# A change to a kernel

A Trainium2 kernel in raw Bass. Each change is traced through the code before it is run; then its result is given, and at the end why.

## The inputs

From the reference program:

~~~python
D_MODEL = 1024
BATCH = 1
SEQ = 256
DEPTH = 1
DEC_BATCH = 8
DEC_SEQ = 8
PAST_LEN = 1024
PAGE_SIZE = 128
GLA_HEADS = 4
GLA_DK = D_MODEL // 2 // GLA_HEADS
GLA_DV = D_MODEL // GLA_HEADS
GLA_LOWRANK = 16
GLA_GATE_NORM = 16.0
GLA_CHUNK = 16
MOBA_HEADS = 8
MOBA_HD = 64
MOBA_BLOCK = 256
MOBA_TOPK = 3
MOBA_QCHUNK = 16
ROPE_THETA = 10000.0
N_EXPERTS = 32
TOP_K = 4
D_FF = D_MODEL
SWIGLU_LIMIT = 7.0
SWIGLU_ALPHA = 1.702
MOE_BLOCK = 128
EPS = 1e-6
GLA_KW = GLA_HEADS * GLA_DK
GLA_VW = GLA_HEADS * GLA_DV
MOBA_W = MOBA_HEADS * MOBA_HD
IN_SPLITS = (GLA_KW, GLA_KW, GLA_VW, GLA_VW, GLA_LOWRANK, MOBA_W, MOBA_W, MOBA_W, D_MODEL, D_MODEL)
IN_WIDTH = 2 * GLA_KW + 2 * GLA_VW + GLA_LOWRANK + 3 * MOBA_W + 2 * D_MODEL
kernel_name = 'hybrid_gla_moba_moe_decode_step'
_drawn_inputs = setup_inputs
def setup_inputs(seed: int = 0) -> dict:
    key = jax.random.key(seed)
    ks = jax.random.split(key, 32)
    n_pages = PAST_LEN // PAGE_SIZE
    n_used = DEC_BATCH * n_pages
    n_pool = n_used + (n_used + 3) // 4
    def nrm(k, shape, scale):
        return jax.random.normal(k, shape, jnp.float32) * scale
    D = D_MODEL
    return {
        'x_prompt': nrm(ks[0], (BATCH, SEQ, D), 1.0),
        'x_sample': nrm(ks[1], (DEC_BATCH, DEC_SEQ, D), 1.0),
        'cache_k': nrm(ks[2], (DEPTH, n_pool, PAGE_SIZE, MOBA_HEADS, MOBA_HD), 1.0),
        'cache_v': nrm(ks[3], (DEPTH, n_pool, PAGE_SIZE, MOBA_HEADS, MOBA_HD), 1.0),
        'state_gla': nrm(ks[4], (DEPTH, DEC_BATCH, GLA_HEADS, GLA_DK, GLA_DV), 1.0),
        'page_table': jax.random.permutation(ks[5], n_pool)[:n_used].reshape(DEC_BATCH, n_pages).astype(jnp.int32),
        'c_prompt': nrm(ks[6], (BATCH, D), 1.0),
        'c_sample': nrm(ks[7], (DEC_BATCH, D), 1.0),
        'w_ada': nrm(ks[8], (DEPTH, D, 6 * D), D ** -0.5),
        'b_ada': nrm(ks[9], (DEPTH, 6 * D), 0.01),
        'g_norm1': 1.0 + nrm(ks[10], (DEPTH, D), 0.02),
        'w_in': nrm(ks[11], (DEPTH, D, IN_WIDTH), D ** -0.5),
        'w_gla_a2': nrm(ks[12], (DEPTH, GLA_LOWRANK, GLA_KW), GLA_LOWRANK ** -0.5),
        'b_gla_a2': nrm(ks[13], (DEPTH, GLA_KW), 0.1),
        'g_gla_head': 1.0 + nrm(ks[14], (DEPTH, GLA_DV), 0.02),
        'w_proj_gla': nrm(ks[15], (DEPTH, GLA_VW, D), GLA_VW ** -0.5),
        'w_proj_moba': nrm(ks[16], (DEPTH, MOBA_W, D), MOBA_W ** -0.5),
        'w_out': nrm(ks[17], (DEPTH, D, D), D ** -0.5),
        'g_norm2': 1.0 + nrm(ks[18], (DEPTH, D), 0.02),
        'w_router': nrm(ks[19], (DEPTH, D, N_EXPERTS), D ** -0.5),
        'b_router': nrm(ks[20], (DEPTH, N_EXPERTS), 0.01),
        'w_gate_up': nrm(ks[21], (DEPTH, N_EXPERTS, D, 2 * D_FF), D ** -0.5),
        'b_gate_up': nrm(ks[22], (DEPTH, N_EXPERTS, 2 * D_FF), 0.01),
        'w_down': nrm(ks[23], (DEPTH, N_EXPERTS, D_FF, D), D_FF ** -0.5),
        'b_down': nrm(ks[24], (DEPTH, N_EXPERTS, D), 0.01),
        'g_final': 1.0 + nrm(ks[25], (D,), 0.02),
    }
def setup_inputs(seed=0):
    import zlib
    import numpy as np
    out = dict(_drawn_inputs(seed))
    spreads = {}
    factors = {'g_norm1': 2.721,
     'g_gla_head': 3.607,
     'b_gate_up': 38.225,
     'b_down': 55.177,
     'g_final': 7.639,
     'g_norm2': 3.526,
     'b_router': 6.247}
    for name, (base, spread) in spreads.items():
        noise = np.random.default_rng([zlib.crc32(name.encode()), seed]).standard_normal(out[name].shape)
        drawn = base * np.exp(spread * noise) if base else spread * noise
        out[name] = __import__('jax').numpy.asarray(drawn.astype(out[name].dtype))
    for name, factor in factors.items():
        out[name] = (out[name] * factor).astype(out[name].dtype)
    return out
~~~

## The kernel

This version passes the check below. Parts that the changes do not touch are left out, as marked.

~~~python
from contextlib import ExitStack
import concourse.bass as bass
from concourse import mybir
F32 = mybir.dt.float32
I32 = mybir.dt.int32
U32 = mybir.dt.uint32
ACT = mybir.ActivationFunctionType
ALU = mybir.AluOpType
AX = mybir.AxisListType.X
P = 128
D = 1024
KD = D // P
NP_TOK, NB, LS = 256, 8, 8
NS_TOK = NB * LS
T = NP_TOK + NS_TOK
TILES = ((0, 128), (128, 128), (256, 64))
GH, DK, DV = 4, 128, 256
CH = 16
MH, HD = 8, 64
PAIRS = MH // 2
PAGE, NPAGES = 128, 8
BLOCK = 256
NBLK = PAGE * NPAGES // BLOCK
NEG = -1e30
GATE_NORM = 16.0
CLAMP = 38.0 * GATE_NORM
EPS = 1e-6
NE, TOPK = 32, 4
BT = 64
NX = 19
NCOL = 52
FREE = 4096
LIMIT, ALPHA = 7.0, 1.702
C_GQ, C_GK, C_GV, C_GR, C_GA = 0, 512, 1024, 2048, 3072
C_MQ, C_MK, C_MV, C_BA, C_BB = 3088, 3600, 4112, 4624, 5648
SLOT = 4096
RING = 6
PRE = 4
NMEM = 27800
V_BADA, V_G1, V_G2, V_GF, V_BA2, V_GH = 0, 48, 56, 64, 72, 76
NVEC = 78
CST = {}
# ... lines 43 to 48 left out
NCST = _at
# ... lines 50 to 65 left out
    half = HD // 2
# ... lines 67 to 83 left out
    def __init__(self, engine, sem):
        self.engine, self.sem, self.fixed, self.local, self.loop, self.per = engine, sem, 0, 0, None, 0
    def link(self, ins):
        ins.then_inc(self.sem, 1)
        self.local += 1
        done = self.fixed + self.local
        self.engine.wait_ge(self.sem, done if self.loop is None else self.loop * self.per + done)
    def enter(self, loop, per):
        self.fixed, self.local, self.loop, self.per = self.fixed + self.local, 0, loop, per
    def leave(self, times):
        assert self.local == self.per, (self.local, self.per)
        self.fixed, self.local, self.loop = self.fixed + times * self.per, 0, None
def decoder_layer(nc, x_prompt, x_sample, cache_k, cache_v, state_gla, page_table, c_prompt, c_sample,
# ... lines 97 to 99 left out
    with ExitStack() as ctx:
        def sb(name, shape, dt=F32):
            return ctx.enter_context(nc.sbuf_tensor(name, shape, dt))
        def sem(name):
            return ctx.enter_context(nc.semaphore(name))
        h2_rows = nc.dram_tensor("h2_rows", [T, D], F32, kind="Internal").ap()
        y_rows = nc.dram_tensor("y_rows", [T * TOPK * 2, D // 2], F32, kind="Internal").ap()
        slot_rows = nc.dram_tensor("slot_rows", [BT * NCOL, 1], I32, kind="Internal").ap()
# ... lines 108 to 110 left out
        def part(base, at, *dims):
            n = 1
            for d in dims:
                n *= d
            v = base[:, at:at + n]
            if len(dims) == 2:
                v = v.rearrange("p (a b) -> p a b", b=dims[1])
            if len(dims) == 3:
                v = v.rearrange("p (a b c) -> p a b c", b=dims[1], c=dims[2])
            return v
        cst = mem[:, 0:NCST]
        def const(name):
            a, n = CST[name]
            return mem[:, a:a + n]
# ... lines 125 to 132 left out
        oTm = part(mem, o + 7680, PAIRS, T)
# ... lines 134 to 137 left out
        mqT = part(mem, o + 13312, PAIRS, T)
        mkT = part(mem, o + 14592, PAIRS, T)
        mv_tok = part(mem, o + 15872, 3, MH * HD)
# ... lines 141 to 150 left out
        kTs = part(mem, g0, PAIRS, PAGE * NPAGES)
        pex = part(mem, g0 + 4096, PAGE * NPAGES + NS_TOK)
        pts = part(mem, g0 + 5184, NPAGES, P)
        pto = part(mem, g0 + 6208, P)
        qs = part(mem, g0 + 6336, PAIRS, 32)
        osm = part(mem, g0 + 6464, P)
# ... lines 157 to 166 left out
        colA = part(mem, small + 72, 16)
        colB = part(mem, small + 88, 16)
        colC = part(mem, small + 104, 16)
        colD = part(mem, small + 120, 16)
# ... lines 171 to 186 left out
        tmp = part(late, 7840, 320)
        m0 = o + 10752
        bias = [part(mem, m0, 3072), part(mem, m0 + 3072, 3072)]
# ... lines 190 to 229 left out
        ps = ctx.enter_context(nc.psum_tensor("ps", [P, 8, 512], F32))
        land = [sem(f"land{i}") for i in range(RING)]
# ... lines 232 to 246 left out
        q_sb, kt2_ps, kt2_a, kt2_d, cs_ps, cs_max, cs_exp, cp_ps, cp_a, cp_d, co_ps, co_sb, cot_ps, cot_sb = (
            sem(n) for n in ("q_sb", "kt2_ps", "kt2_a", "kt2_d", "cs_ps", "cs_max", "cs_exp", "cp_ps", "cp_a", "cp_d",
# ... lines 249 to 265 left out
        N_ADA = [[0, 1, 2, 3], [7, 9, 11, 13], [15, 17, 19, 20]]
        N_GQ, N_GK, N_TM, N_GR = 4, 5, (6, 8, 10, 12, 14), (16, 18)
        N_S0, N_BA, N_CACHE, N_PROJ = 21, 23, 27, 43
        N_PRE = 48
        w_in2 = w_in[0]
        w2d = {N_GQ: (w_in2, C_GQ), N_GK: (w_in2, C_GK)}
        for c, c0 in enumerate((C_GV, C_GV + 512, C_MQ, C_MK, C_MV)):
# ... lines 273 to 275 left out
        for n, w, c0 in ((N_PROJ, w_proj_gla, 0), (N_PROJ + 1, w_proj_gla, 512), (N_PROJ + 3, w_out, 0), (N_PROJ + 4, w_out, 512)):
            w2d[n] = (w[0], c0)
        ada_of = {N_ADA[g][q]: (g, q) for g in range(3) for q in range(4)}
        landed, total = {}, [0] * PRE
# ... lines 280 to 292 left out
        for half in range(2):
# ... lines 294 to 296 left out
        for j, jobs in enumerate((4, 8, 16, 20, 24)):
            used[N_PROJ + j] = (pj_ps, jobs)
        def item(n):
            return ring[:, n % PRE, :].rearrange("p (a b) -> p a b", b=512)
        def wait_item(eng, n):
            eng.wait_ge(land[n % PRE], landed[n])
        k_pages = cache_k[0].rearrange("n s h d -> n s (h d)")
        v_pages = cache_v[0].rearrange("n s h d -> n s (h d)")
# ... lines 305 to 356 left out
            def pages_of(b, n):
                for j in range(NPAGES):
                    page = sp.value_load(ptab[0:1, bass.ds(b * NPAGES + j, 1)], min_val=0, max_val=cache_k.shape[1] - 1)
                    sp.dma_start(item(n)[:, j, :], (v_pages if (n - N_CACHE) % 2 else k_pages)[bass.ds(page, 1)]
                                 .rearrange("o s n -> s (o n)")).then_inc(land[n % PRE], 16)
# ... lines 362 to 375 left out
            def expert_slot(e, s):
                if s < PRE:
                    sp.dma_start(ring[:, s, :].rearrange("p (k n) -> p k n", k=2),
                                 w_gate_up[0, bass.ds(e, 1), 2 * P * s:2 * P * (s + 1), :].rearrange("o (k p) n -> p (o k) n", p=P)).then_inc(land[s], 16)
                else:
                    k = s - PRE
                    sp.dma_start(ring[:, s, :].rearrange("p (k n) -> p k n", k=4),
                                 w_down[0, bass.ds(e, 1), 4 * P * k:4 * P * (k + 1), :].rearrange("o (k p) n -> p (o k) n", p=P)).then_inc(land[s], 16)
            def expert_bias(e, par):
                sp.dma_start(bias[par][0:1, 0:2 * D], b_gate_up[0, bass.ds(e, 1), :]).then_inc(b_land[par], 16)
                sp.dma_start(bias[par][0:1, 2 * D:3 * D], b_down[0, bass.ds(e, 1), :]).then_inc(b_land[par], 16)
# ... lines 387 to 399 left out
            def expert_loads(e):
                for s in range(RING):
                    sp.wait_ge(slot_used, e * RING + (s + 1 - RING))
                    expert_slot(e, s)
# ... lines 404 to 434 left out
        def _(pe):
            mm = nc.tensor.matmul
            def tr(out, in_, n=P):
                return nc.tensor.transpose(out, in_, ident[0:n, 0:n])
# ... lines 439 to 456 left out
            def ada(g, q):
                if q == 0 and g:
                    pe.wait_ge(mod_done, g)
                elif q == 0:
                    pe.wait_ge(cT_sb, 1)
                wait_item(pe, N_ADA[g][q])
                w = ring[:, N_ADA[g][q] % PRE, :].rearrange("p (k n) -> p k n", k=2)
                for k in range(2):
                    for j in range(4):
                        last = mm(ps[32 * j:32 * j + 32, 6, :], scT[:, 2 * q + k, :], w[:, k, 512 * j:512 * j + 512],
                                  start=q == 0 and k == 0, stop=q == 3 and k == 1)
                last.then_inc(ada_ps, 1)
            def ada_rows(g):
                pe.wait_ge(mod_rows, g + 1)
                for c in range(4):
                    last = tr(ps[:, 7, c * P:(c + 1) * P], mod_sb[:, c * P:(c + 1) * P])
                last.then_inc(modT_ps, 1)
# ... lines 474 to 476 left out
            def fm_free(n):
                if n >= 3:
                    pe.wait_ge(fm_sb, n - 2)
                    if 13 <= n - 3 < 21:
                        pe.wait_ge(gr_sb, n - 15)
            def fm(n, w, M=P):
                fm_free(n)
                for k in range(KD):
                    if n == 0:
                        pe.wait_ge(h_done, k + 1)
                    last = mm(ps[0:M, n % 3, 0:T], w[:, k, :], hT[:, k, :], start=k == 0, stop=k == KD - 1)
                last.then_inc(fm_ps, 1)
            def fm_item(n0, it):
                wait_item(pe, it)
                for m in range(4):
                    fm(n0 + m, item(it)[:, :, m * P:(m + 1) * P])
# ... lines 493 to 529 left out
            for t, (t0, n) in enumerate(TILES):
# ... lines 531 to 535 left out
                for h in range(GH):
# ... lines 537 to 547 left out
                    def delta(c):
                        if 8 * u + c >= 2:
                            pe.wait_ge(s_new, 8 * u + c - 1)
                        mm(ps[:, c % 2, 0:DV], km[0:n, u % 2, c, :], values, start=True, stop=True).then_inc(d_ps, 1)
                    if t == 2 and h == 0:
                        wait_item(pe, N_S0)
# ... lines 554 to 556 left out
                    for c in range(8):
# ... lines 558 to 561 left out
                        else:
                            prior = ring[:, (N_S0 + c // 4) % PRE, ((c % 4) * GH + h) * DV:((c % 4) * GH + h + 1) * DV]
                        mm(ps[0:n, 5 + u % 2, 0:DV], qm[:, u % 2, c, 0:n], prior, start=False, stop=c == 7).then_inc(o_part, 1)
                        if c < 6:
                            delta(c + 2)
# ... lines 567 to 577 left out
            def prompt_scores(h):
                p, q0 = h // 2, HD * (h % 2)
                if h >= 2:
                    pe.wait_ge(ms_max, h - 1)
                mm(ps[:, h % 2, 0:128], mqT[q0:q0 + HD, p, 0:128], mkT[q0:q0 + HD, p, 0:128], start=True, stop=True)
                mm(ps[:, h % 2, 128:384], mqT[q0:q0 + HD, p, 128:256], mkT[q0:q0 + HD, p, 0:256], start=True, stop=True).then_inc(ms_ps, 1)
            prompt_scores(0)
            for h in range(MH):
# ... lines 586 to 598 left out
                mm(ps[:, bank, HD:2 * HD], ptp[:, h % 2, P:2 * P], mv_tok[:, 0, hs], start=True, stop=False)
                mm(ps[:, bank, HD:2 * HD], ptp[:, h % 2, 2 * P:3 * P], mv_tok[:, 1, hs], start=False, stop=True).then_inc(mo_ps, 1)
            pe.wait_ge(mo_sb, MH)
            for p in range(PAIRS):
# ... lines 603 to 606 left out
            with pe.Fori(0, NB // 2) as i:
                for sub in range(2):
                    b = i * 2 + sub
                    nk, nv = N_CACHE + 2 * sub, N_CACHE + 2 * sub + 1
                    pe.wait_ge(land[nk % PRE], i * (16 * NPAGES) + landed[nk])
                    for jj in range(2 * PAIRS):
                        p, f = divmod(jj, 2)
                        if jj >= 4:
                            pe.wait_ge(kt2_d if jj % 2 else kt2_a, b * 4 + (jj - 4) // 2 + 1)
                        for q in range(4):
                            last = tr(ps[:, jj % 4, q * P:(q + 1) * P], item(nk)[:, 4 * f + q, p * P:(p + 1) * P])
                        last.then_inc(kt2_ps, 1)
                    pe.wait_ge(kt2_a, b * 4 + 4)
                    pe.wait_ge(kt2_d, b * 4 + 4)
                    pe.wait_ge(q_sb, b + 1)
                    for f in range(2):
                        for p in range(PAIRS):
                            mm(ps[32 * p:32 * p + 32, 4 + f, :], qs[:, p, :], kTs[:, p, 512 * f:512 * f + 512], start=True, stop=True)
                    for p in range(PAIRS):
                        last = mm(ps[32 * p:32 * p + 32, 6, 0:NS_TOK], qs[:, p, :], mkT[:, p, NP_TOK:T], start=True, stop=True)
                    last.then_inc(cs_ps, 1)
                    pe.wait_ge(cs_exp, b + 1)
                    for j in range(NPAGES):
                        last = tr(ps[:, j // 4, (j % 4) * P:(j % 4 + 1) * P], pex[:, j * P:(j + 1) * P])
                    last = tr(ps[0:NS_TOK, 2, 0:P], pex[:, PAGE * NPAGES:])
                    last.then_inc(cp_ps, 1)
                    pe.wait_ge(cp_a, b + 1)
                    pe.wait_ge(cp_d, b + 1)
                    pe.wait_ge(land[nv % PRE], i * (16 * NPAGES) + landed[nv])
                    for j in range(NPAGES + 1):
                        for p in range(PAIRS):
                            if j < NPAGES:
                                last = mm(ps[32 * p:32 * p + 32, 7, 0:P], pts[:, j, 32 * p:32 * p + 32], item(nv)[:, j, p * P:(p + 1) * P],
                                          start=j == 0, stop=False)
                            else:
                                last = mm(ps[32 * p:32 * p + 32, 7, 0:P], pto[0:NS_TOK, 32 * p:32 * p + 32],
                                          mv_tok[0:NS_TOK, 2, p * P:(p + 1) * P], start=False, stop=True)
                    last.then_inc(co_ps, 1)
                    pe.wait_ge(co_sb, b + 1)
                    tr(ps[:, 6, 0:P], osm).then_inc(cot_ps, 1)
                    pe.wait_ge(cot_sb, b + 1)
# ... lines 648 to 689 left out
            def xe_transposes(par, n, gathered):
                pe.wait_ge(x_land[par], gathered)
                pe.sem_inc(turns, 1)
                for k in range(KD):
                    last = tr(ps[:, par, k * BT:(k + 1) * BT], x_in[par][0:BT, k * P:(k + 1) * P], BT)
                last.then_inc(xe_ps, 1)
# ... lines 696 to 759 left out
        def _(act):
# ... lines 761 to 770 left out
            def shifted(shift, before):
                for k in range(KD):
                    act.wait_ge(hp_sb, before + k + 1)
                    a.activation(hT[:, k, 0:NP_TOK], hT[:, k, 0:NP_TOK], ACT.Identity, bias=modT[:, shift, k, 0:1]).then_inc(h_done, 1)
            shifted(0, 0)
            for n in range(13):
# ... lines 777 to 782 left out
                elif n < 9:
                    a.copy(gkT[:, n - 5, :], bank).then_inc(fm_sb, 1)
                else:
                    h = n - 9
                    a.activation(elT[:, h, :], bank, ACT.Identity, bias=vT[:, V_BA2 + h:V_BA2 + h + 1]).then_inc(fm_sb, 1)
            act.wait_ge(gla_d, 1)
            a.activation(eqT, eqT, ACT.Exp).then_inc(act_step, 1)
            act.wait_ge(act_step, 1)
            a.activation(eqT, eqT, ACT.Ln, bias=1.0).then_inc(gla_a, 1)
            act.wait_ge(gla_d, 3)
            a.activation(ekT, eqT, ACT.Exp, scale=-1.0 / GATE_NORM).then_inc(act_step, 1)
            act.wait_ge(act_step, 2)
            a.activation(eqT, eqT, ACT.Exp, scale=1.0 / GATE_NORM).then_inc(act_step, 1)
            a.activation(e0T, bT, ACT.Exp, scale=1.0 / GATE_NORM).then_inc(gla_a, 1)
            act.wait_ge(gla_d, 4)
            a.activation(elT, elT, ACT.Exp, scale=1.0 / GATE_NORM).then_inc(gla_a, 1)
            for n in range(13, 21):
                act.wait_ge(fm_ps, n + 1)
                a.activation(grT[:, n - 13, :], ps[:, n % 3, 0:T], ACT.Sigmoid).then_inc(fm_sb, 1)
            for n in range(21, 29):
                act.wait_ge(fm_ps, n + 1)
                which, p = divmod(n - 21, 4)
                a.copy((mqT, mkT)[which][:, p, :], ps[:, n % 3, 0:T]).then_inc(fm_sb, 1)
            for t, (t0, n) in enumerate(TILES):
                for h in range(GH):
                    u = GH * t + h
                    act.wait_ge(o_part, 8 * u + 8)
                    if u:
                        act.wait_ge(o_sq, u)
                        act.wait_ge(o_norm, u)
                    a.activation(tmp[0:n, 0:DV], ps[0:n, 5 + u % 2, 0:DV], ACT.Square, accum_out=colA[0:n, 0:1]).then_inc(act_step, 1)
                    act.wait_ge(act_step, 4 + u)
                    a.activation(colC[0:n, 0:1], colA[0:n, 0:1], ACT.Sqrt, scale=1.0 / DV, bias=eps[0:n]).then_inc(o_sq, 1)
            for n in range(29, 45):
                act.wait_ge(fm_ps, n + 1)
                m = n - 29
                a.activation((baT if m < 8 else bbT)[:, m % 8, :], ps[:, n % 3, 0:T], ACT.Sigmoid).then_inc(fm_sb, 1)
            for h in range(MH):
                act.wait_ge(ms_max, h + 1)
# ... lines 822 to 831 left out
                if h >= 2:
                    act.wait_ge(mo_ps, h - 1)
                a.copy(ptp[:, h % 2, :], ps[:, 3 + h % 2, 0:384]).then_inc(mt_sb, 1)
            act.wait_ge(mot_ps, 1)
            for f in range(2):
                a.copy(oTm[:, 2 * f:2 * f + 2, 0:NP_TOK], ps[:, 3 + f, :].rearrange("p (a b) -> p a b", b=NP_TOK)).then_inc(mot_sb, 1)
            with act.Fori(0, NB // 2) as i:
                for sub in range(2):
                    b = i * 2 + sub
                    for jj in range(0, 8, 2):
                        act.wait_ge(kt2_ps, b * 8 + jj + 1)
                        a.copy(kTs[:, jj // 2, 0:512], ps[:, jj % 4, :]).then_inc(kt2_a, 1)
                    act.wait_ge(cs_max, b + 1)
                    for j in range(NBLK + 1):
                        c0, c1 = (BLOCK * j, BLOCK * (j + 1)) if j < NBLK else (PAGE * NPAGES, PAGE * NPAGES + NS_TOK)
                        src = ps[:, 4 + j // 2, (j % 2) * BLOCK:(j % 2 + 1) * BLOCK] if j < NBLK else tmp[:, 0:NS_TOK]
                        last = a.activation(pex[:, c0:c1], src, ACT.Exp, scale=HD ** -0.5, bias=colB[:, j:j + 1], accum_out=colC[:, j:j + 1])
                    last.then_inc(cs_exp, 1)
                    act.wait_ge(cp_ps, b + 1)
                    a.copy(pts[:, 0:4, :], ps[:, 0, :].rearrange("p (a b) -> p a b", b=P))
                    a.copy(pto[0:NS_TOK, :], ps[0:NS_TOK, 2, 0:P]).then_inc(cp_a, 1)
            act.wait_ge(ss2_ps, 1)
            a.activation(rstd, ps[:, 4, 0:T], ACT.Sqrt, scale=1.0 / D, bias=eps).then_inc(rms_sb, 1)
            shifted(3, KD)
            for j in range(6):
                t, f = divmod(j, 2)
                n = TILES[t][1]
                act.wait_ge(h2t_ps, j + 1)
                a.copy(h2_tok[0:n, t, 512 * f:512 * f + 512], ps[0:n, j % 4, :]).then_inc(h2t_sb, 1)
            act.wait_ge(g_max, 1)
            for t, (t0, n) in enumerate(TILES):
                last = a.activation(gates[0:n, t, :], top[0:n, t, 0:TOPK], ACT.Exp, bias=colD[0:n, t:t + 1], accum_out=gsum[0:n, t:t + 1])
            last.then_inc(g_exp, 1)
            def expert(par, n):
                act.wait_ge(xe_ps, n + 1)
                a.copy(xeT[par], ps[:, par, :].rearrange("p (k n) -> p k n", n=BT)).then_inc(xe_sb, 1)
                act.wait_ge(glu_sb, n + 1)
                a.activation(sig, glu, ACT.Sigmoid, scale=ALPHA).then_inc(sig_sb, 1)
                act.wait_ge(at_ps, n + 1)
                a.copy(actT, ps[:, 6, :].rearrange("p (c f n) -> p c f n", c=4, f=2)).then_inc(at_sb, 1)
            with act.Fori(0, NE // 2) as i:
                for par in range(2):
# ... lines 874 to 881 left out
            act.wait_ge(ss3_ps, 1)
            a.activation(rstd_tail, ps[:, 6, 0:T], ACT.Sqrt, scale=1.0 / D, bias=eps).then_inc(rms_sb, 1)
            for j in range(6):
                t, f = divmod(j, 2)
                n = TILES[t][1]
                act.wait_ge(ft_ps, j + 1)
                a.copy(ring[0:n, 3 + t, 512 * f:512 * f + 512], ps[0:n, j, :]).then_inc(ft_sb, 1)
        @block.vector
        def _(dve):
# ... lines 891 to 906 left out
            def inverse_rms(sm, n):
                dve.wait_ge(sm, n)
                link(v.reciprocal(rstd, rstd))
            inverse_rms(rms_sb, 1)
            def modulation(g):
                dve.wait_ge(ada_ps, 4 * g + 4)
                v.tensor_copy(mod_sb, ps[:, 6, :]).then_inc(mod_rows, 1)
                dve.wait_ge(modT_ps, g + 1)
                dve.wait_ge(vecT_sb, 1)
                for j in range(4):
                    src = ps[:, 7, :].rearrange("p (c r) -> p c r", c=4)[:, :, 32 * j:32 * j + 9]
                    add = vT[:, V_BADA + 16 * g + 4 * j:V_BADA + 16 * g + 4 * j + 4, None].to_broadcast([P, 4, 9])
                    last = v.tensor_tensor(modT[:, 2 * g + j // 2, 4 * (j % 2):4 * (j % 2) + 4, :], src, add, ALU.add)
                last.then_inc(mod_done, 1)
            def modulated(shift, gain, scale):
                g = vT[:, gain:gain + KD, None].to_broadcast([P, KD, 9])
                hs = hT[:, :, NP_TOK:T].rearrange("p k (b l) -> p k b l", l=LS)
                link(v.scalar_tensor_tensor(s1, modT[:, scale], 1.0, g, ALU.add, ALU.mult))
                link(v.tensor_tensor(hT[:, :, NP_TOK:T], xT[:, :, NP_TOK:T], rstd[:, None, NP_TOK:T].to_broadcast([P, KD, NS_TOK]), ALU.mult))
                link(v.tensor_tensor(hs, hs, s1[:, :, 1:9, None].to_broadcast([P, KD, NB, LS]), ALU.mult))
                v.tensor_tensor(hs, hs, modT[:, shift, :, 1:9, None].to_broadcast([P, KD, NB, LS]), ALU.add).then_inc(hs_done, 1)
                for k in range(KD):
                    v.scalar_tensor_tensor(hT[:, k, 0:NP_TOK], xT[:, k, 0:NP_TOK], s1[:, k, 0:1], rstd[:, 0:NP_TOK], ALU.mult, ALU.mult).then_inc(hp_sb, 1)
# ... lines 930 to 932 left out
            def chunks(x, which):
                if which == 0:
                    return x[:, :, 0:NP_TOK].rearrange("p h (c l) -> p h c l", l=CH)
                return x[:, :, NP_TOK:T].rearrange("p h (c l) -> p h c l", l=LS)
            def against(out, at):
                for w, ln in ((0, CH), (1, LS)):
                    b = chunks(bT, w)
                    ref = b[:, :, :, at(ln):at(ln) + 1]
                    for h in range(GH):
                        yield chunks(out, w)[:, h], b[:, h], ref[:, h].to_broadcast([P, b.shape[2], ln])
# ... lines 943 to 1005 left out
            for t, (t0, n) in enumerate(TILES):
                ln = CH if t < 2 else LS
                for h in range(GH):
# ... lines 1009 to 1016 left out
                    dve.wait_ge(att_ps, u + 1)
                    v.tensor_tensor(att[0:n, u % 2, 0:n], ps[0:n, 4, 0:n], const("gla_p" if t < 2 else "gla_s")[0:n, 0:n], ALU.mult).then_inc(att_sb, 1)
                    dve.wait_ge(kt_ps, t + 1)
                    v.tensor_tensor(km[0:n, u % 2], ps[0:n, 3, None, h * DK:(h + 1) * DK].to_broadcast([n, 8, DK]),
                                    const("rows_p" if t < 2 else "rows_s")[0:n, :, None].to_broadcast([n, 8, DK]), ALU.mult).then_inc(km_sb, 1)
                    for c in range(8):
                        dve.wait_ge(d_ps, 8 * u + c + 1)
# ... lines 1024 to 1035 left out
                    if t and h == 0:
                        dve.wait_ge(ot_ps, t)
                    v.tensor_scalar(o_tok[0:n, h * DV:(h + 1) * DV], ps[0:n, 5 + u % 2, 0:DV], colB[0:n, 0:1], None, ALU.mult).then_inc(o_norm, 1)
                dve.wait_ge(ot_ps, t + 1)
                for f in range(2):
# ... lines 1041 to 1047 left out
            def prompt_out(h):
                dve.wait_ge(mo_ps, h + 1)
                link(v.reciprocal(colD[:, 2 * (h % 2):2 * (h % 2) + 2], colC[:, 2 * (h % 2):2 * (h % 2) + 2]))
                for t in range(2):
                    last = v.tensor_scalar(om_tok[:, t, h * HD:(h + 1) * HD], ps[:, 5 + h % 2, t * HD:(t + 1) * HD],
                                           colD[:, 2 * (h % 2) + t:2 * (h % 2) + t + 1], None, ALU.mult)
                last.then_inc(mo_sb, 1)
            for h in range(MH):
# ... lines 1056 to 1061 left out
                link(v.tensor_reduce(colA[:, 1:2], x[:, P:3 * P], AX, ALU.max))
                v.tensor_scalar(colB[:, 2 * (h % 2):2 * (h % 2) + 2], colA[:, 0:2], -HD ** -0.5, None, ALU.mult).then_inc(ms_max, 1)
                if h:
                    prompt_out(h - 1)
# ... lines 1066 to 1068 left out
            with dve.Fori(0, NB // 2) as i:
                st.enter(i, 22)
                for sub in range(2):
                    b = i * 2 + sub
                    for hh in range(2):
                        rows = slice(64 * hh, 64 * hh + 64)
                        last = v.tensor_copy(qs[rows, :, 8 * hh:8 * hh + 8], mqT[rows, :, bass.ds(b * LS + NP_TOK, LS)])
                    last.then_inc(q_sb, 1)
                    for jj in range(1, 8, 2):
                        dve.wait_ge(kt2_ps, b * 8 + jj + 1)
                        v.tensor_copy(kTs[:, jj // 2, 512:1024], ps[:, jj % 4, :]).then_inc(kt2_d, 1)
                    dve.wait_ge(cs_ps, b + 1)
                    sc = ps[:, 4:6, :].rearrange("p a (b c) -> p a b c", c=BLOCK)
                    gsum4 = colA[:, 0:4]
                    v.tensor_reduce(gsum4.rearrange("p (a b) -> p a b", b=2), sc, AX, ALU.add)
                    v.tensor_reduce(colD[:, 0:4].rearrange("p (a b) -> p a b", b=2), sc, AX, ALU.max)
                    link(v.tensor_tensor(tmp[:, 0:NS_TOK], ps[:, 6, 0:NS_TOK], const("own")[:, bass.ds(b * NS_TOK, NS_TOK)], ALU.add))
                    v.tensor_reduce(colD[:, 4:5], tmp[:, 0:NS_TOK], AX, ALU.max)
                    mine = gsum4[:, :, None].to_broadcast([P, 4, 4])
                    other = gsum4[:, None, :].to_broadcast([P, 4, 4])
                    w = tmp[:, 64:80].rearrange("p (a b) -> p a b", b=4)
                    w2 = tmp[:, 80:96].rearrange("p (a b) -> p a b", b=4)
                    tri = const("tri").rearrange("p (a b) -> p a b", b=4)
                    v.tensor_tensor(w, other, mine, ALU.is_gt)
                    link(v.tensor_tensor(w2, other, mine, ALU.is_equal))
                    link(v.tensor_tensor(w2, w2, tri, ALU.mult))
                    link(v.tensor_tensor(w, w, w2, ALU.add))
                    link(v.tensor_reduce(colA[:, 4:8], w, AX, ALU.add))
                    link(v.tensor_scalar(colA[:, 8:12], colA[:, 4:8], 3.0, NEG, ALU.is_ge, ALU.mult))
                    link(v.tensor_tensor(colD[:, 0:4], colD[:, 0:4], colA[:, 8:12], ALU.add))
                    link(v.tensor_reduce(colD[:, 5:6], colD[:, 0:5], AX, ALU.max))
                    link(v.tensor_scalar(colB[:, 4:5], colD[:, 5:6], -HD ** -0.5, None, ALU.mult))
                    v.tensor_scalar(colB[:, 0:4], colA[:, 8:12], colB[:, 4:5], None, ALU.add).then_inc(cs_max, 1)
                    dve.wait_ge(cs_exp, b + 1)
                    link(v.tensor_reduce(colD[:, 8:9], colC[:, 0:5], AX, ALU.add))
                    link(v.reciprocal(colD[:, 9:10], colD[:, 8:9]))
                    dve.wait_ge(cp_ps, b + 1)
                    v.tensor_copy(pts[:, 4:8, :], ps[:, 1, :].rearrange("p (a b) -> p a b", b=P)).then_inc(cp_d, 1)
                    dve.wait_ge(co_ps, b + 1)
                    v.tensor_scalar(osm, ps[:, 7, 0:P], colD[:, 9:10], None, ALU.mult).then_inc(co_sb, 1)
                    dve.wait_ge(cot_ps, b + 1)
                    for hh in range(2):
                        rows = slice(64 * hh, 64 * hh + 64)
                        src = ps[rows, 6, 0:P].rearrange("p (a r) -> p a r", r=32)[:, :, 8 * hh:8 * hh + 8]
                        last = v.tensor_copy(oTm[rows, :, bass.ds(b * LS + NP_TOK, LS)], src)
                    last.then_inc(cot_sb, 1)
            st.leave(NB // 2)
            for n in range(24):
# ... lines 1117 to 1124 left out
                else:
                    v.scalar_tensor_tensor(xT[:, m, 0:NP_TOK], bank[:, 0:NP_TOK], modT[:, 2, m, 0:1], xT[:, m, 0:NP_TOK], ALU.mult, ALU.add)
                    w = tmp[:, 0:NS_TOK].rearrange("p (b l) -> p b l", l=LS)
                    link(v.tensor_tensor(w, bank[:, NP_TOK:T].rearrange("p (b l) -> p b l", l=LS),
                                         modT[:, 2, m, 1:9, None].to_broadcast([P, NB, LS]), ALU.mult))
                    v.tensor_tensor(xT[:, m, NP_TOK:T], xT[:, m, NP_TOK:T], tmp[:, 0:NS_TOK], ALU.add).then_inc(pj_sb, 1)
                    dve.wait_ge(pj_sb, n + 1)
                    v.tensor_tensor(sq[:, m, :], xT[:, m, :], xT[:, m, :], ALU.mult).then_inc(sq2_sb, 1)
# ... lines 1133 to 1135 left out
            for par in range(2):
                v.memset(bias[par], 0.0).then_inc(zero_sb, 1)
            for par in range(2):
                last = v.memset(x_in[par], 0.0)
# ... lines 1140 to 1150 left out
            link(last)
            v.tensor_scalar(colD[:, 0:3], top[:, :, 0], -1.0, None, ALU.mult).then_inc(g_max, 1)
            link(v.tensor_copy(topf, topi[:]))
            for t in range(3):
# ... lines 1155 to 1200 left out
            v.tensor_scalar(row_ix[:], slots[:], 2.0, const("half"), ALU.mult, ALU.add).then_inc(ix_done, 1)
# ... lines 1202 to 1274 left out
            def gather(par, col, turn):
                g.tensor_copy(tok_col[0:BT, par:par + 1], tok_ix[0:BT, bass.ds(col, 1)]).then_inc(ix_sb, 1)
                pool.wait_ge(ix_sb, turn)
                pool.sem_inc(turns, 1)
                pool.indirect_dma_start(out=x_in[par][0:BT, :], out_offset=None, in_=h2_rows,
                                        in_offset=bass.IndirectOffsetOnAxis(ap=tok_col[0:BT, par:par + 1], axis=0),
                                        bounds_check=T - 1, oob_is_err=False).then_inc(x_land[par], 16)
            def scatter(par, col, turn):
                g.tensor_copy(row_col[:, par:par + 1], row_ix[:, bass.ds(col, 1)]).then_inc(ix_sb, 1)
                pool.wait_ge(ix_sb, turn)
                pool.sem_inc(turns, 1)
                pool.indirect_dma_start(out=y_rows, out_offset=bass.IndirectOffsetOnAxis(ap=row_col[:, par:par + 1], axis=0),
                                        in_=y_out[par], in_offset=None, bounds_check=T * TOPK * 2 - 1, oob_is_err=False).then_inc(y_sent[par], 16)
# ... lines 1288 to 1314 left out
_INS = ['x_prompt', 'x_sample', 'cache_k', 'cache_v', 'state_gla', 'page_table', 'c_prompt', 'c_sample',
        'w_ada', 'b_ada', 'g_norm1', 'w_in', 'w_gla_a2', 'b_gla_a2', 'g_gla_head', 'w_proj_gla', 'w_proj_moba',
        'w_out', 'g_norm2', 'w_router', 'b_router', 'w_gate_up', 'b_gate_up', 'w_down', 'b_down', 'g_final']
_OUTS = [(1, 256, 1024), (8, 8, 1024), (1, 1, 256, 8, 64), (1, 1, 256, 8, 64), (1, 1, 4, 128, 256),
         (1, 8, 8, 8, 64), (1, 8, 8, 8, 64), (1, 8, 4, 128, 256)]
def kernel(**inputs):
    import numpy as np
    import concourse.bacc as bacc
    from concourse.bass_utils import run_bass_kernel_spmd
    nc = bacc.Bacc("TRN2", target_bir_lowering=False, num_devices=1)
    arrays = {f"in_{name}": np.ascontiguousarray(inputs[name]) for name in _INS}
    arrays["in_consts"] = constants()
    args = [nc.dram_tensor(n, a.shape, mybir.dt.from_np(a.dtype), kind="ExternalInput").ap() for n, a in arrays.items()]
    args += [nc.dram_tensor(f"out_{i}", shape, F32, kind="ExternalOutput").ap() for i, shape in enumerate(_OUTS)]
    decoder_layer(nc, *args)
    r = run_bass_kernel_spmd(nc, [arrays], core_ids=[0])
    return tuple(r.results[0][f"out_{i}"] for i in range(len(_OUTS)))
~~~

## The check

Each version is built for the chip and then run in the instruction-level simulator with its race detector on. The run must end, and the outputs must be finite and agree with the reference within bounds. A version can fail by a data race, a semaphore race, a deadlock, NaN or inf, wrong values, a read of memory that it has not written, or a refusal by the build. The simulator fills memory that was never written with NaN and refuses most reads of bytes that still belong to an earlier tile.

## Change 1, to the kernel above

~~~diff
--- before.py
+++ after.py
@@ -244,8 +244,8 @@
         o_sq, o_norm, ot_ps, ot_sb = (sem(n) for n in ("o_sq", "o_norm", "ot_ps", "ot_sb"))
         ms_ps, ms_max, ms_exp, mt_ps, mt_sb, mo_ps, mo_sb, mot_ps, mot_sb = (
             sem(n) for n in ("ms_ps", "ms_max", "ms_exp", "mt_ps", "mt_sb", "mo_ps", "mo_sb", "mot_ps", "mot_sb"))
-        q_sb, kt2_ps, kt2_a, kt2_d, cs_ps, cs_max, cs_exp, cp_ps, cp_a, cp_d, co_ps, co_sb, cot_ps, cot_sb = (
-            sem(n) for n in ("q_sb", "kt2_ps", "kt2_a", "kt2_d", "cs_ps", "cs_max", "cs_exp", "cp_ps", "cp_a", "cp_d",
+        q_sb, kt2_ps, kt2_sb, cs_ps, cs_max, cs_exp, cp_ps, cp_a, cp_d, co_ps, co_sb, cot_ps, cot_sb = (
+            sem(n) for n in ("q_sb", "kt2_ps", "kt2_sb", "cs_ps", "cs_max", "cs_exp", "cp_ps", "cp_a", "cp_d",
                              "co_ps", "co_sb", "cot_ps", "cot_sb"))
         pj_ps, pj_sb, sq2_sb, ss2_ps, rt_ps, h2t_ps, h2t_sb, h2_out = (
             sem(n) for n in ("pj_ps", "pj_sb", "sq2_sb", "ss2_ps", "rt_ps", "h2t_ps", "h2t_sb", "h2_out"))
@@ -604,47 +604,75 @@
                     last = tr(ps[:, 3 + p // 2, (p % 2) * 256 + t * P:(p % 2) * 256 + (t + 1) * P], om_tok[:, t, p * P:(p + 1) * P])
             last.then_inc(mot_ps, 1)
             pe.wait_ge(mot_sb, 2)
-            with pe.Fori(0, NB // 2) as i:
+            def probs_copied(n):
+                pe.wait_ge(cp_a, n)
+                pe.wait_ge(cp_d, n)
+            def cache_keys(b, half, par):
+                nk = N_CACHE + 2 * par
+                pe.wait_ge(land[nk % PRE], half * (16 * NPAGES) + landed[nk])
+                for jj in range(2 * PAIRS):
+                    p, f = divmod(jj, 2)
+                    if jj >= 4:
+                        pe.wait_ge(kt2_sb, b * 8 + jj - 3)
+                    for q in range(4):
+                        last = tr(ps[:, jj % 4, q * P:(q + 1) * P], item(nk)[:, 4 * f + q, p * P:(p + 1) * P])
+                    last.then_inc(kt2_ps, 1)
+            def cache_scores(b):
+                pe.wait_ge(kt2_sb, b * 8 + 8)
+                pe.wait_ge(q_sb, b + 1)
+                for f in range(2):
+                    for p in range(PAIRS):
+                        mm(ps[32 * p:32 * p + 32, 4 + f, :], qs[:, p, :], kTs[:, p, 512 * f:512 * f + 512], start=True, stop=True)
+                for p in range(PAIRS):
+                    last = mm(ps[32 * p:32 * p + 32, 6, 0:NS_TOK], qs[:, p, :], mkT[:, p, NP_TOK:T], start=True, stop=True)
+                last.then_inc(cs_ps, 1)
+            def cache_probs(b, keys_before):
+                pe.wait_ge(kt2_sb, keys_before)
+                pe.wait_ge(cs_exp, b + 1)
+                for j in range(NPAGES):
+                    last = tr(ps[:, j // 4, (j % 4) * P:(j % 4 + 1) * P], pex[:, j * P:(j + 1) * P])
+                last = tr(ps[0:NS_TOK, 2, 0:P], pex[:, PAGE * NPAGES:])
+                last.then_inc(cp_ps, 1)
+            def cache_values(b, half, par):
+                nv = N_CACHE + 2 * par + 1
+                pe.wait_ge(land[nv % PRE], half * (16 * NPAGES) + landed[nv])
+                for j in range(NPAGES + 1):
+                    for p in range(PAIRS):
+                        if j < NPAGES:
+                            last = mm(ps[32 * p:32 * p + 32, 7, 0:P], pts[:, j, 32 * p:32 * p + 32], item(nv)[:, j, p * P:(p + 1) * P],
+                                      start=j == 0, stop=False)
+                        else:
+                            last = mm(ps[32 * p:32 * p + 32, 7, 0:P], pto[0:NS_TOK, 32 * p:32 * p + 32],
+                                      mv_tok[0:NS_TOK, 2, p * P:(p + 1) * P], start=False, stop=True)
+                last.then_inc(co_ps, 1)
+            def cache_out(b):
+                pe.wait_ge(co_sb, b + 1)
+                tr(ps[:, 7, 0:P], osm).then_inc(cot_ps, 1)
+            cache_keys(0, 0, 0)
+            cache_scores(0)
+            cache_keys(1, 0, 1)
+            cache_probs(0, 15)
+            def cache_turn(b, half, par):
+                cache_scores(b)
+                probs_copied(b)
+                cache_keys(b + 1, half + par, 1 - par)
+                pe.wait_ge(cot_sb, b - 1)
+                cache_values(b - 1, half + par - 1, 1 - par)
+                cache_probs(b, b * 8 + 15)
+                cache_out(b - 1)
+            with pe.Fori(0, NB // 2 - 1) as i:
                 for sub in range(2):
-                    b = i * 2 + sub
-                    nk, nv = N_CACHE + 2 * sub, N_CACHE + 2 * sub + 1
-                    pe.wait_ge(land[nk % PRE], i * (16 * NPAGES) + landed[nk])
-                    for jj in range(2 * PAIRS):
-                        p, f = divmod(jj, 2)
-                        if jj >= 4:
-                            pe.wait_ge(kt2_d if jj % 2 else kt2_a, b * 4 + (jj - 4) // 2 + 1)
-                        for q in range(4):
-                            last = tr(ps[:, jj % 4, q * P:(q + 1) * P], item(nk)[:, 4 * f + q, p * P:(p + 1) * P])
-                        last.then_inc(kt2_ps, 1)
-                    pe.wait_ge(kt2_a, b * 4 + 4)
-                    pe.wait_ge(kt2_d, b * 4 + 4)
-                    pe.wait_ge(q_sb, b + 1)
-                    for f in range(2):
-                        for p in range(PAIRS):
-                            mm(ps[32 * p:32 * p + 32, 4 + f, :], qs[:, p, :], kTs[:, p, 512 * f:512 * f + 512], start=True, stop=True)
-                    for p in range(PAIRS):
-                        last = mm(ps[32 * p:32 * p + 32, 6, 0:NS_TOK], qs[:, p, :], mkT[:, p, NP_TOK:T], start=True, stop=True)
-                    last.then_inc(cs_ps, 1)
-                    pe.wait_ge(cs_exp, b + 1)
-                    for j in range(NPAGES):
-                        last = tr(ps[:, j // 4, (j % 4) * P:(j % 4 + 1) * P], pex[:, j * P:(j + 1) * P])
-                    last = tr(ps[0:NS_TOK, 2, 0:P], pex[:, PAGE * NPAGES:])
-                    last.then_inc(cp_ps, 1)
-                    pe.wait_ge(cp_a, b + 1)
-                    pe.wait_ge(cp_d, b + 1)
-                    pe.wait_ge(land[nv % PRE], i * (16 * NPAGES) + landed[nv])
-                    for j in range(NPAGES + 1):
-                        for p in range(PAIRS):
-                            if j < NPAGES:
-                                last = mm(ps[32 * p:32 * p + 32, 7, 0:P], pts[:, j, 32 * p:32 * p + 32], item(nv)[:, j, p * P:(p + 1) * P],
-                                          start=j == 0, stop=False)
-                            else:
-                                last = mm(ps[32 * p:32 * p + 32, 7, 0:P], pto[0:NS_TOK, 32 * p:32 * p + 32],
-                                          mv_tok[0:NS_TOK, 2, p * P:(p + 1) * P], start=False, stop=True)
-                    last.then_inc(co_ps, 1)
-                    pe.wait_ge(co_sb, b + 1)
-                    tr(ps[:, 6, 0:P], osm).then_inc(cot_ps, 1)
-                    pe.wait_ge(cot_sb, b + 1)
+                    cache_turn(i * 2 + 1 + sub, i + sub, 1 - sub)
+            cache_scores(NB - 1)
+            probs_copied(NB - 1)
+            pe.wait_ge(cot_sb, NB - 2)
+            cache_values(NB - 2, NB // 2 - 1, 0)
+            cache_probs(NB - 1, NB * 8)
+            cache_out(NB - 2)
+            probs_copied(NB)
+            pe.wait_ge(cot_sb, NB - 1)
+            cache_values(NB - 1, NB // 2 - 1, 1)
+            cache_out(NB - 1)
             for n in range(24):
                 which, m = divmod(n, KD)
                 it = N_PROJ + (m // 4 if which == 0 else 2 if which == 1 else 3 + m // 4)
@@ -835,21 +863,26 @@
             act.wait_ge(mot_ps, 1)
             for f in range(2):
                 a.copy(oTm[:, 2 * f:2 * f + 2, 0:NP_TOK], ps[:, 3 + f, :].rearrange("p (a b) -> p a b", b=NP_TOK)).then_inc(mot_sb, 1)
-            with act.Fori(0, NB // 2) as i:
-                for sub in range(2):
-                    b = i * 2 + sub
-                    for jj in range(0, 8, 2):
-                        act.wait_ge(kt2_ps, b * 8 + jj + 1)
-                        a.copy(kTs[:, jj // 2, 0:512], ps[:, jj % 4, :]).then_inc(kt2_a, 1)
-                    act.wait_ge(cs_max, b + 1)
-                    for j in range(NBLK + 1):
-                        c0, c1 = (BLOCK * j, BLOCK * (j + 1)) if j < NBLK else (PAGE * NPAGES, PAGE * NPAGES + NS_TOK)
-                        src = ps[:, 4 + j // 2, (j % 2) * BLOCK:(j % 2 + 1) * BLOCK] if j < NBLK else tmp[:, 0:NS_TOK]
-                        last = a.activation(pex[:, c0:c1], src, ACT.Exp, scale=HD ** -0.5, bias=colB[:, j:j + 1], accum_out=colC[:, j:j + 1])
-                    last.then_inc(cs_exp, 1)
-                    act.wait_ge(cp_ps, b + 1)
-                    a.copy(pts[:, 0:4, :], ps[:, 0, :].rearrange("p (a b) -> p a b", b=P))
-                    a.copy(pto[0:NS_TOK, :], ps[0:NS_TOK, 2, 0:P]).then_inc(cp_a, 1)
+            def cache_keys(b):
+                for jj in range(8):
+                    act.wait_ge(kt2_ps, b * 8 + jj + 1)
+                    f = jj % 2
+                    a.copy(kTs[:, jj // 2, 512 * f:512 * f + 512], ps[:, jj % 4, :]).then_inc(kt2_sb, 1)
+            def cache_exp(b):
+                act.wait_ge(cs_max, b + 1)
+                for j in range(NBLK + 1):
+                    c0, c1 = (BLOCK * j, BLOCK * (j + 1)) if j < NBLK else (PAGE * NPAGES, PAGE * NPAGES + NS_TOK)
+                    src = ps[:, 4 + j // 2, (j % 2) * BLOCK:(j % 2 + 1) * BLOCK] if j < NBLK else tmp[:, 0:NS_TOK]
+                    last = a.activation(pex[:, c0:c1], src, ACT.Exp, scale=HD ** -0.5, bias=colB[:, j:j + 1], accum_out=colC[:, j:j + 1])
+                last.then_inc(cs_exp, 1)
+                act.wait_ge(cp_ps, b + 1)
+                a.copy(pts[:, 0:4, :], ps[:, 0, :].rearrange("p (a b) -> p a b", b=P))
+                a.copy(pto[0:NS_TOK, :], ps[0:NS_TOK, 2, 0:P]).then_inc(cp_a, 1)
+            cache_keys(0)
+            with act.Fori(0, NB - 1) as b:
+                cache_keys(b + 1)
+                cache_exp(b)
+            cache_exp(NB - 1)
             act.wait_ge(ss2_ps, 1)
             a.activation(rstd, ps[:, 4, 0:T], ACT.Sqrt, scale=1.0 / D, bias=eps).then_inc(rms_sb, 1)
             shifted(3, KD)
@@ -1066,53 +1099,68 @@
             prompt_out(MH - 1)
             dve.wait_ge(mot_sb, 2)
             link(v.memset(qs, 0.0))
-            with dve.Fori(0, NB // 2) as i:
-                st.enter(i, 22)
-                for sub in range(2):
-                    b = i * 2 + sub
-                    for hh in range(2):
-                        rows = slice(64 * hh, 64 * hh + 64)
-                        last = v.tensor_copy(qs[rows, :, 8 * hh:8 * hh + 8], mqT[rows, :, bass.ds(b * LS + NP_TOK, LS)])
-                    last.then_inc(q_sb, 1)
-                    for jj in range(1, 8, 2):
-                        dve.wait_ge(kt2_ps, b * 8 + jj + 1)
-                        v.tensor_copy(kTs[:, jj // 2, 512:1024], ps[:, jj % 4, :]).then_inc(kt2_d, 1)
-                    dve.wait_ge(cs_ps, b + 1)
-                    sc = ps[:, 4:6, :].rearrange("p a (b c) -> p a b c", c=BLOCK)
-                    gsum4 = colA[:, 0:4]
-                    v.tensor_reduce(gsum4.rearrange("p (a b) -> p a b", b=2), sc, AX, ALU.add)
-                    v.tensor_reduce(colD[:, 0:4].rearrange("p (a b) -> p a b", b=2), sc, AX, ALU.max)
-                    link(v.tensor_tensor(tmp[:, 0:NS_TOK], ps[:, 6, 0:NS_TOK], const("own")[:, bass.ds(b * NS_TOK, NS_TOK)], ALU.add))
-                    v.tensor_reduce(colD[:, 4:5], tmp[:, 0:NS_TOK], AX, ALU.max)
-                    mine = gsum4[:, :, None].to_broadcast([P, 4, 4])
-                    other = gsum4[:, None, :].to_broadcast([P, 4, 4])
-                    w = tmp[:, 64:80].rearrange("p (a b) -> p a b", b=4)
-                    w2 = tmp[:, 80:96].rearrange("p (a b) -> p a b", b=4)
-                    tri = const("tri").rearrange("p (a b) -> p a b", b=4)
-                    v.tensor_tensor(w, other, mine, ALU.is_gt)
-                    link(v.tensor_tensor(w2, other, mine, ALU.is_equal))
-                    link(v.tensor_tensor(w2, w2, tri, ALU.mult))
-                    link(v.tensor_tensor(w, w, w2, ALU.add))
-                    link(v.tensor_reduce(colA[:, 4:8], w, AX, ALU.add))
-                    link(v.tensor_scalar(colA[:, 8:12], colA[:, 4:8], 3.0, NEG, ALU.is_ge, ALU.mult))
-                    link(v.tensor_tensor(colD[:, 0:4], colD[:, 0:4], colA[:, 8:12], ALU.add))
-                    link(v.tensor_reduce(colD[:, 5:6], colD[:, 0:5], AX, ALU.max))
-                    link(v.tensor_scalar(colB[:, 4:5], colD[:, 5:6], -HD ** -0.5, None, ALU.mult))
-                    v.tensor_scalar(colB[:, 0:4], colA[:, 8:12], colB[:, 4:5], None, ALU.add).then_inc(cs_max, 1)
-                    dve.wait_ge(cs_exp, b + 1)
-                    link(v.tensor_reduce(colD[:, 8:9], colC[:, 0:5], AX, ALU.add))
-                    link(v.reciprocal(colD[:, 9:10], colD[:, 8:9]))
-                    dve.wait_ge(cp_ps, b + 1)
-                    v.tensor_copy(pts[:, 4:8, :], ps[:, 1, :].rearrange("p (a b) -> p a b", b=P)).then_inc(cp_d, 1)
-                    dve.wait_ge(co_ps, b + 1)
-                    v.tensor_scalar(osm, ps[:, 7, 0:P], colD[:, 9:10], None, ALU.mult).then_inc(co_sb, 1)
-                    dve.wait_ge(cot_ps, b + 1)
-                    for hh in range(2):
-                        rows = slice(64 * hh, 64 * hh + 64)
-                        src = ps[rows, 6, 0:P].rearrange("p (a r) -> p a r", r=32)[:, :, 8 * hh:8 * hh + 8]
-                        last = v.tensor_copy(oTm[rows, :, bass.ds(b * LS + NP_TOK, LS)], src)
-                    last.then_inc(cot_sb, 1)
-            st.leave(NB // 2)
+            def queries(b):
+                for hh in range(2):
+                    rows = slice(64 * hh, 64 * hh + 64)
+                    last = v.tensor_copy(qs[rows, :, 8 * hh:8 * hh + 8], mqT[rows, :, bass.ds(b * LS + NP_TOK, LS)])
+                last.then_inc(q_sb, 1)
+            def cache_max(b):
+                dve.wait_ge(cs_ps, b + 1)
+                sc = ps[:, 4:6, :].rearrange("p a (b c) -> p a b c", c=BLOCK)
+                gsum4 = colA[:, 0:4]
+                v.tensor_reduce(gsum4.rearrange("p (a b) -> p a b", b=2), sc, AX, ALU.add)
+                v.tensor_reduce(colD[:, 0:4].rearrange("p (a b) -> p a b", b=2), sc, AX, ALU.max)
+                link(v.tensor_tensor(tmp[:, 0:NS_TOK], ps[:, 6, 0:NS_TOK], const("own")[:, bass.ds(b * NS_TOK, NS_TOK)], ALU.add))
+                v.tensor_reduce(colD[:, 4:5], tmp[:, 0:NS_TOK], AX, ALU.max)
+                mine = gsum4[:, :, None].to_broadcast([P, 4, 4])
+                other = gsum4[:, None, :].to_broadcast([P, 4, 4])
+                w = tmp[:, 64:80].rearrange("p (a b) -> p a b", b=4)
+                w2 = tmp[:, 80:96].rearrange("p (a b) -> p a b", b=4)
+                tri = const("tri").rearrange("p (a b) -> p a b", b=4)
+                v.tensor_tensor(w, other, mine, ALU.is_gt)
+                link(v.tensor_tensor(w2, other, mine, ALU.is_equal))
+                link(v.tensor_tensor(w2, w2, tri, ALU.mult))
+                link(v.tensor_tensor(w, w, w2, ALU.add))
+                link(v.tensor_reduce(colA[:, 4:8], w, AX, ALU.add))
+                link(v.tensor_scalar(colA[:, 8:12], colA[:, 4:8], 3.0, NEG, ALU.is_ge, ALU.mult))
+                link(v.tensor_tensor(colD[:, 0:4], colD[:, 0:4], colA[:, 8:12], ALU.add))
+                link(v.tensor_reduce(colD[:, 5:6], colD[:, 0:5], AX, ALU.max))
+                link(v.tensor_scalar(colB[:, 4:5], colD[:, 5:6], -HD ** -0.5, None, ALU.mult))
+                v.tensor_scalar(colB[:, 0:4], colA[:, 8:12], colB[:, 4:5], None, ALU.add).then_inc(cs_max, 1)
+            def cache_probs(b):
+                dve.wait_ge(cs_exp, b + 1)
+                link(v.tensor_reduce(colD[:, 8:9], colC[:, 0:5], AX, ALU.add))
+                link(v.reciprocal(colD[:, 9:10], colD[:, 8:9]))
+                dve.wait_ge(cp_ps, b + 1)
+                v.tensor_copy(pts[:, 4:8, :], ps[:, 1, :].rearrange("p (a b) -> p a b", b=P)).then_inc(cp_d, 1)
+            def cache_scale(b):
+                dve.wait_ge(co_ps, b + 1)
+                v.tensor_scalar(osm, ps[:, 7, 0:P], colD[:, 9:10], None, ALU.mult).then_inc(co_sb, 1)
+            def cache_out(b):
+                dve.wait_ge(cot_ps, b + 1)
+                for hh in range(2):
+                    rows = slice(64 * hh, 64 * hh + 64)
+                    src = ps[rows, 7, 0:P].rearrange("p (a r) -> p a r", r=32)[:, :, 8 * hh:8 * hh + 8]
+                    last = v.tensor_copy(oTm[rows, :, bass.ds(b * LS + NP_TOK, LS)], src)
+                last.then_inc(cot_sb, 1)
+            queries(0)
+            cache_max(0)
+            queries(1)
+            cache_probs(0)
+            with dve.Fori(0, NB - 2) as i:
+                st.enter(i, 11)
+                cache_max(i + 1)
+                queries(i + 2)
+                cache_scale(i)
+                cache_probs(i + 1)
+                cache_out(i)
+            st.leave(NB - 2)
+            cache_max(NB - 1)
+            cache_scale(NB - 2)
+            cache_probs(NB - 1)
+            cache_out(NB - 2)
+            cache_scale(NB - 1)
+            cache_out(NB - 1)
             for n in range(24):
                 which, m = divmod(n, KD)
                 dve.wait_ge(pj_ps, n + 1)
~~~

### Trace

1. The hunks in order.
- Semaphores: `kt2_a` and `kt2_d` become one `kt2_sb`.
- PE: the loop over batches is pipelined. Keys of b+1 go before the values of b-1. The output transpose moves from bank 6 to bank 7. It touches banks 0 to 7, `land`, `kt2_ps`, `kt2_sb`, `cs_*`, `cp_*`, `co_*`, `cot_*`.
- ACT: it now makes all eight key copies into `kTs`, one batch ahead of the exponentials.
- DVE: the key copies go. `queries`, `cache_max`, `cache_scale`, `cache_probs` and `cache_out` are reordered, with `st.enter(i, 11)` over NB-2 = 6 trips. `cache_out` reads bank 7.

2. Counts of `kt2_sb`. ACT adds one per copy, so batch b ends at 8b+8. PE, for jj >= 4, executes `pe.wait_ge(kt2_sb, b * 8 + jj - 3)`. At b=0, jj=4 this is 1, the copy of bank 0; at jj=7 it is 4, the copy of bank 3. At b=7, jj=7 it is 60, the copy jj=3. All match. For jj < 4 the previous batch's copies must be done: `cache_scores(b)` waits `b * 8 + 8` before `cache_keys(b + 1)`.

3. Do the key transposes overwrite probabilities in banks 0 to 2? Batch 2's keys come in turn b=1, after `probs_copied(1)`, which waits `cp_a` and `cp_d` at 1. Batch 0's copies out of banks 0, 1 and 2 are then done. In the middle turn b=4, `probs_copied(4)` covers batch 3. Before keys(1) no probabilities exist. The other way round, `cache_probs(0, 15)` needs keys(1) jj=4,5,6 copied from banks 0,1,2, which are increments 13, 14, 15. Copy jj=7 may still read bank 3, which the probabilities do not write. Turn b uses `b * 8 + 15`, the same relation. The tail uses 64, all copies.

4. Can ACT overwrite `kTs` while scores still read it? ACT's `cache_keys(b+1)` does not wait on `cs_ps`. It waits `kt2_ps` at 8(b+1)+1, incremented by a transpose issued on PE after scores(b). A transpose is a matmul in transpose mode, and the Trainium skill (TensorE) says matmuls start and complete in program order. The increment therefore implies scores(b) has finished. The new reliance holds.

5. Score banks 4, 5, 6. Scores(1) follows `cache_probs(0, 15)`, which waits `cs_exp` at 1. ACT had waited `cs_max` at 1, after DVE's reads of banks 4 to 6. Both readers are done. Moving the output transpose out of bank 6 removes a conflict with scores(b+1).

6. Bank 7 and `osm`. Values(b-1) first waits `cot_sb` at b-1: turn 1 waits 0, turn 2 waits 1 (batch 0 read out), turn 6 waits 5, and the tail waits 6 and 7. The transpose waits `co_sb`, so DVE's scaled read of bank 7 is done. DVE reads the transposed result only after `cot_ps`. `osm` is rewritten by `cache_scale(i)`, after `cache_out(i-1)` waited for the transpose that read it. The four column quadrants each open with `start=j == 0`, and no other write falls between opening and closing, since the probability transposes come after the whole values block. Accumulation is intact.

7. `pts`, `pto`, `pex`. Values(b-1) precedes probs(b) on PE, so `cp_ps` at b+1 implies those reads finished. ACT and DVE both wait it before overwriting `pts`. Values(b-1) needs the copies of b-1, covered by `probs_copied(b)` earlier in the turn; the tail has `probs_copied(NB)` for batch 7. `pex` is rewritten in `cache_exp(b+1)`, after `cache_exp(b)` waited `cp_ps` at b+1.

8. Small columns. Does `cache_max(b+1)` destroy live values? It writes `colD` 0:6, `colA` 0:12, `colB` 0:5 and `tmp`. DVE's `cache_probs(b)` has waited `cs_exp` at b+1, so ACT no longer reads `colB` or `tmp`. `colD[:, 9:10]` lies outside and survives until `cache_scale(b)`. `cache_probs(b+1)` rewrites column 9 only after `cache_scale(b)`, with a linked reduction in between. `colC` is rewritten by ACT only after `cs_max` for b+1, which follows the linked reduction of `colC` in `cache_probs(b)`.

9. Queries. `queries(b+1)` runs after `cache_max(b)` waited `cs_ps` at b+1, so scores(b) no longer reads `qs`. Scores(b) waits `q_sb` at b+1. Trips i=0..5 produce queries 2..7, with 0 and 1 ahead. Eight in total, and the other rows keep the memset zeros.

10. Links. `cache_max` has nine: `tmp`, `w2`, `w2`, `w`, `colA` 4:8, `colA` 8:12, `colD` 0:4, `colD` 5, `colB` 4. `cache_probs` has two. The trip has 11, as `st.enter(i, 11)` states. `leave` adds 6*11, and links before and after are counted through `fixed` and `local`. The unlinked `colD` 4 maximum is covered by later linked instructions before it is read.

11. Ring parity. Sub 0: b=2i+1, half=i, par=1. Keys(2i+2) take half i+1, par 0; values(2i) take half i, par 0. Sub 1: b=2i+2, half=i+1, par=0. Keys(2i+3) take half i+1, par 1; values(2i+1) take half i, par 1. All right. Trips i=0..2 give b=1..6. The tail takes values 6 and 7 with half 3, par 0 and 1. Slots for items 27 to 30 are 3, 0, 1, 2, one item per pair each.

12. Can the loader starve PE? The refill waits are in omitted lines. If the refills run in item order on consumption, keys(3) comes behind the refill with values(2), which needs values(0) consumed. Values(0) runs in turn 1, keys(3) in turn 2. With four slots in rotation this order progresses.

13. Cycle across engines in turn b. PE scores(b) feeds DVE `cache_max(b)`. PE keys(b+1) feeds ACT `cache_keys(b+1)`, then `cache_exp(b)` gets `cs_max`. Values(b-1) gives `co_ps` to `cache_scale(b-1)`. Probs(b) gets `cs_exp` and serves ACT and DVE. `cache_out(b-1)` on PE then finds `co_sb`, and DVE gets `cot_ps`. Each wait has its producer earlier. The tail has the same order. No cycle.

14. The removed wait on the last `cot_sb`: after the loop nothing printed waits for 8. Who protects `oTm` for batch 7? The projection's `which == 0` jobs use the gla weights; `oTm` belongs to `which == 1`, from n=8. DVE serves projection job 0 only after `cache_out(NB - 1)`. PE's bank waits on `pj_sb` are in omitted lines; any bank reuse within eight jobs orders n=8 behind a DVE completion later than the `oTm` write. Job 7 would touch bank 7 only if eight banks were rotated. This cannot be read from the print and remains the residual doubt. Banks 0 to 2 are free by `probs_copied(8)`, bank 3 by `kt2_sb` 64.

15. Legality. ACT reads PSUM and writes fp32 SBUF in the added copies, which is allowed. The transpose goes to fp32 PSUM. No memory was added, and one semaphore fewer is used.

16. Weighing: no printed line yields a fault. The riskiest new access is batch 7's `oTm` read without its own `cot_sb` wait, closed by DVE order behind `pj_sb` if banks are reused early. The next is the `kTs` overwrite, closed by `act.wait_ge(kt2_ps, b * 8 + jj + 1)` with PE completion order. The forecast is a pass.

Verdict before the run: it passes the check (chance of passing: 85 in 100).

### Result

The version passed the check.

## Why change 1 passed

A near version failed with a data race:

~~~text
PsumBankConflict: PSUM bank conflict (core 0): PE WRITE(ps) and the earlier Activation READ(ps) both use PSUM bank 0, partitions 0-31, and nothing orders them: the earlier instruction is Activation instruction #141 and engine PE is only synchronized with Activation instructions through #140.
Prior Instruction I-4138 : ACT TensorCopy wait:S[cp_ps]>=R[Activation_tmp_4095] out=[dt.float32@mem_set+24705:[[27800, 128], [1, 512]]] in=[dt.float32@ps_set:[[4096, 128], [1, 512]]] 
[cut]
~~~

From that version to this one:

~~~diff
--- before.py
+++ after.py
@@ -605,4 +605,7 @@
             last.then_inc(mot_ps, 1)
             pe.wait_ge(mot_sb, 2)
+            def probs_copied(n):
+                pe.wait_ge(cp_a, n)
+                pe.wait_ge(cp_d, n)
             def cache_keys(b, half, par):
                 nk = N_CACHE + 2 * par
@@ -633,6 +636,4 @@
             def cache_values(b, half, par):
                 nv = N_CACHE + 2 * par + 1
-                pe.wait_ge(cp_a, b + 1)
-                pe.wait_ge(cp_d, b + 1)
                 pe.wait_ge(land[nv % PRE], half * (16 * NPAGES) + landed[nv])
                 for j in range(NPAGES + 1):
@@ -654,4 +655,5 @@
             def cache_turn(b, half, par):
                 cache_scores(b)
+                probs_copied(b)
                 cache_keys(b + 1, half + par, 1 - par)
                 pe.wait_ge(cot_sb, b - 1)
@@ -663,9 +665,11 @@
                     cache_turn(i * 2 + 1 + sub, i + sub, 1 - sub)
             cache_scores(NB - 1)
-            pe.wait_ge(cot_sb, NB - 1)
+            probs_copied(NB - 1)
+            pe.wait_ge(cot_sb, NB - 2)
             cache_values(NB - 2, NB // 2 - 1, 0)
             cache_probs(NB - 1, NB * 8)
             cache_out(NB - 2)
-            pe.wait_ge(cot_sb, NB)
+            probs_copied(NB)
+            pe.wait_ge(cot_sb, NB - 1)
             cache_values(NB - 1, NB // 2 - 1, 1)
             cache_out(NB - 1)
~~~

The easiest break is PSUM banks 0 to 2, which hold key transposes and probability transposes in turn. `cache_turn(b)` writes batch b+1's keys there, so the copies of batch b-1's probabilities must be done. `probs_copied(b)` waits `cp_a` and `cp_d` at b, and both engines' copies for batches 0 to b-1 are then counted.

The near version kept those waits in `cache_values`, after `cache_keys(b + 1, ...)`. Its `cache_scores(b)` waited `kt2_sb` only to 8b+8, and ACT reaches that before `cache_exp(b-1)` copies bank 0. For jj < 4 the keys add no wait on ACT or DVE, only the one on `land`. The message names the PE write of bank 0 against an ACT copy that waits on `cp_ps` and reads 512 columns from the start of `ps`: that is `a.copy(pts[:, 0:4, :], ...)`. PE was synchronized only through #140, likely the last exponential, whose `cs_exp` PE had awaited. The first trip, b=1, is the likely one.

The near tail also waited `cot_sb` at 7 before `cache_values(NB - 2, ...)`, though the seventh increment needs the later `cache_out(NB - 2)`: a hang (not run). This version waits 6, then 7.

The rule is the message's, and the Trainium skill (PSUM) agrees: two engines on one bank and quadrant must be ordered.

The trace in hindsight. Step 3 decided it: it asked whether key transposes overwrite uncopied probabilities and closed it with `probs_copied`, exactly what the near version lacked. Step 6 likewise recounted the `cot_sb` waits as 0, 1, 5, then 6 and 7. Steps 12 and 14 rested on left-out lines: the refill waits, and the PE bank waits that order batch 7's `oTm` write before projection jobs from n=8. The pass settles both for the simulator, not for a chip. Step 16 ranked `oTm` as riskiest, while the near run shows the reuse of bank 0 was the tight place.

To carry over. When a loop is pipelined so that the next batch's writes move ahead of the current consumer, check that waits for PSUM copies move ahead of the first new write to those banks, and recount every drain threshold in the tail.
